# A change to a kernel

A Trainium2 kernel in raw Bass. Each change is traced through the code before it is run; then its result is given, and at the end why.

## The inputs

From the reference program:

~~~python
D_MODEL = 1024
BATCH = 1
SEQ = 128
DEPTH = 2
DEC_BATCH = 1
DEC_SEQ = 512
PAST_LEN = 128
GRID_W = 64
D_MIX = D_MODEL
D_ATTN = D_MIX // 2
D_CONV = D_MIX - D_ATTN
N_HEADS = 4
HEAD_DIM = D_ATTN // (2 * N_HEADS)
V_DIM = 2 * HEAD_DIM
CONV_W = 3
D_FF = 2816
ROPE_BASE = 10000.0
EPS = 1e-6
Q_BLOCK = 128
N_MOD = 6
D_IN = 3 * D_ATTN + 3 * D_CONV
SPLITS = (D_ATTN, 2 * D_ATTN, 3 * D_ATTN, 3 * D_ATTN + D_CONV, 3 * D_ATTN + 2 * D_CONV)
kernel_name = 'hybrid_diffattn_shortconv_dit_step'
_drawn_inputs = setup_inputs
def setup_inputs(seed: int = 0) -> dict:
    key = jax.random.key(seed)
    ks = jax.random.split(key, 24)
    f32 = jnp.float32
    nrm = lambda k, shape, s: jax.random.normal(k, shape, f32) * s
    return {
        'x_prompt': nrm(ks[0], (BATCH, SEQ, D_MODEL), 1.0),
        'x_sample': nrm(ks[1], (DEC_BATCH, DEC_SEQ, D_MODEL), 1.0),
        'cache_k': nrm(ks[2], (DEC_BATCH, DEPTH, PAST_LEN, N_HEADS, 2, HEAD_DIM), 1.0),
        'cache_v': nrm(ks[3], (DEC_BATCH, DEPTH, PAST_LEN, N_HEADS, V_DIM), 1.0),
        'c': nrm(ks[4], (DEC_BATCH, D_MODEL), 1.0),
        'c_ctx': nrm(ks[5], (D_MODEL,), 1.0),
        'w_mod': nrm(ks[6], (DEPTH, D_MODEL, N_MOD * D_MODEL), D_MODEL ** -0.5),
        'b_mod': nrm(ks[7], (DEPTH, N_MOD * D_MODEL), 0.02),
        'norm1_g': 1.0 + nrm(ks[8], (DEPTH, D_MODEL), 0.02),
        'w_in': nrm(ks[9], (DEPTH, D_MODEL, D_IN), D_MODEL ** -0.5),
        'q_norm_g': 1.0 + nrm(ks[10], (DEPTH, HEAD_DIM), 0.02),
        'k_norm_g': 1.0 + nrm(ks[11], (DEPTH, HEAD_DIM), 0.02),
        'lambda_q1': nrm(ks[12], (DEPTH, HEAD_DIM), 0.1),
        'lambda_k1': nrm(ks[13], (DEPTH, HEAD_DIM), 0.1),
        'lambda_q2': nrm(ks[14], (DEPTH, HEAD_DIM), 0.1),
        'lambda_k2': nrm(ks[15], (DEPTH, HEAD_DIM), 0.1),
        'subln_g': 1.0 + nrm(ks[16], (DEPTH, V_DIM), 0.02),
        'conv_w': nrm(ks[17], (DEPTH, CONV_W, D_CONV), CONV_W ** -0.5),
        'conv_norm_g': 1.0 + nrm(ks[18], (DEPTH, D_CONV), 0.02),
        'w_out': nrm(ks[19], (DEPTH, D_MIX, D_MODEL), D_MIX ** -0.5),
        'norm2_g': 1.0 + nrm(ks[20], (DEPTH, D_MODEL), 0.02),
        'w_up': nrm(ks[21], (DEPTH, D_MODEL, 2 * D_FF), D_MODEL ** -0.5),
        'ffn_conv_w': nrm(ks[22], (DEPTH, CONV_W, 2 * D_FF), CONV_W ** -0.5),
        'w_down': nrm(ks[23], (DEPTH, D_FF, D_MODEL), D_FF ** -0.5),
    }
def setup_inputs(seed=0):
    import zlib
    import numpy as np
    out = dict(_drawn_inputs(seed))
    spreads = {}
    factors = {'norm1_g': 2.932,
     'q_norm_g': 8.0,
     'lambda_q1': 3.171,
     'lambda_q2': 4.166,
     'lambda_k2': 5.615,
     'subln_g': 6.35,
     'conv_norm_g': 5.401,
     'norm2_g': 3.163}
    for name, (base, spread) in spreads.items():
        noise = np.random.default_rng([zlib.crc32(name.encode()), seed]).standard_normal(out[name].shape)
        drawn = base * np.exp(spread * noise) if base else spread * noise
        out[name] = __import__('jax').numpy.asarray(drawn.astype(out[name].dtype))
    for name, factor in factors.items():
        out[name] = (out[name] * factor).astype(out[name].dtype)
    return out
~~~

## The kernel

This version passes the check below. Parts that the changes do not touch are left out, as marked.

~~~python
import math
from contextlib import ExitStack
import concourse.bass as bass
import numpy as np
from concourse import mybir
F32 = mybir.dt.float32
F32R = mybir.dt.float32r
ALU = mybir.AluOpType
ACT = mybir.ActivationFunctionType
AX = mybir.AxisListType
ds = bass.ds
P = 128
D = 1024
KT = D // P
DEPTH = 2
SEQ, DEC, PAST = 128, 512, 128
NH, HD, VD = 4, 64, 128
# ... lines 18 to 22 left out
SCALE = HD ** -0.5
T = 644
HALF = T // 2
C_PROMPT, C_SAMPLE = 1, 130
TOK_TILES = [C_PROMPT] + [C_SAMPLE + P * i for i in range(DEC // P)]
NT = len(TOK_TILES)
# ... lines 29 to 33 left out
B_SUM, C_SUM = 6, 400
N_KEY = PAST + DEC
TILE_SEQ = [0] + [1] * (DEC // P)
K_PROMPT, K_PAST, K_SAMPLE = 0, SEQ, SEQ + PAST
UC = 256
SLOT = KT * UC
# ... lines 40 to 44 left out
N_SPLIT = 54
SPLIT_SLOT = N_SPLIT // 2
# ... lines 47 to 53 stand in the diff
LAG = 3
QUAD = 32
# ... lines 56 to 78 left out
V_BMOD, V_N1, V_N2, V_CONV, V_CNG, V_SUB, V_FFN = 0, 48, 56, 64, 76, 80, 128
V_FT = 2 * FF // P
V_N = V_FFN + 3 * V_FT
ROUNDS = NH * NT
HALVES = 24
N_SMALL = 15
YT_BANKS = [2, 3, 6, 7, 0, 1, 4, 5, 2, 3]
# ... lines 86 to 93 stand in the diff
                norm2_g, w_up, ffn_conv_w, w_down, ident_in, rope_in, y_prompt, y_sample, new_k, new_v):
    ctx = ExitStack()
    with ctx:
        def sb(name, shape, dt=F32, scope=None):
            return (scope or ctx).enter_context(nc.sbuf_tensor(name, shape, dt))
# ... lines 99 to 107 stand in the diff
        rms5 = sb("rms5", [P, NT])
        ssq = sb("ssq", [P, T])
        sq = sb("sq", [P, T])
        diag = sq
        tmp = sb("tmp", [P, 2, T])
        ident = sb("ident", [P, P])
        ones = sb("ones", [P, P])
        junk = sb("junk", [P, VD])
# ... lines 116 to 130 stand in the diff
        mx = sb("mx", [P, 2, 2])
        nbias = sb("nbias", [P, 2, 2])
        sums = sb("sums", [P, 2, 2])
        rec = sb("rec", [P, 2, 2])
# ... lines 135 to 149 left out
        xin = sb("xin", [P, NT, D], scope=stage)
# ... lines 151 to 165 left out
        crow = sb("crow", [P, P], scope=setup)
# ... lines 167 to 170 left out
        ps = ctx.enter_context(nc.psum_tensor("ps", [P, 8, 512], F32))
        scores = ps[:, 2:5, :].rearrange("p b n -> p (b n)")
        probsT = ps[:, 5:7, :].rearrange("p b n -> p (b n)")
        tmp_t = tmp[:, :, :].rearrange("p a n -> p (a n)")[:, 0:KT * P].rearrange("p (k n) -> p k n", n=P)
        tmp_h = tmp[:, :, :].rearrange("p a (b n) -> p (a b) n", n=HALF)
# ... lines 176 to 181 stand in the diff
        mod_used = sem("mod_used")
        row_read, modT_full, mod_ready = sem("row_read"), sem("modT_full"), sem("mod_ready")
        c_in, small_in, ffn_in, x_in, kv_in, out_done = (
            sem(s) for s in ("c_in", "small_in", "ffn_in", "x_in", "kv_in", "out_done"))
        bank3_first = sem("bank3_first")
        sq_added, y_out = sem("sq_added"), sem("y_out")
        const_ready, silu_c, setup_full, setup_read = (sem("const_ready"), sem("silu_c"), sem("setup_full"),
                                                       sem("setup_read"))
        lam_ready, lam_exp, cT_ready = sem("lam_ready"), sem("lam_exp"), sem("cT_ready")
        xT_full, xT_read = sem("xT_full"), sem("xT_read")
        x_ready, sq_ready, ssq_ready = sem("x_ready"), sem("sq_ready"), sem("ssq_ready")
        stat_full, rms_ready = sem("stat_full"), sem("rms_ready")
        sum_ready = sem("sum_ready")
        diag_ready, rb_full = sem("diag_ready"), sem("rb_full")
        tmp_ready, hh_ready, h_ready = sem("tmp_ready"), sem("hh_ready"), sem("h_ready")
        qkv_full, qkv_read, qsq_ready, qsum_ready, qrms_ready, qk_ready, qkT_full, qkT_read, v_ready = (
            sem(s) for s in ("qkv_full", "qkv_read", "qsq_ready", "qsum_ready", "qrms_ready", "qk_ready",
                             "qkT_full", "qkT_read", "v_ready"))
        nk_out = sem("nk_out")
        conv_full, cg_read, xb_read = sem("conv_full"), sem("cg_read"), sem("xb_read")
        qk_full, max_ready, exp_done, a_ready, aT_full, aT_ready, pv_full, o_read = (
            sem(s) for s in ("qk_full", "max_ready", "exp_done", "a_ready", "aT_full", "aT_ready", "pv_full",
                             "o_read"))
        orms_ready, on_ready, oT_full, oT_hi, oT_read, mix_ready = (
            sem(s) for s in ("orms_ready", "on_ready", "oT_full", "oT_hi", "oT_read", "mix_ready"))
        out_full = sem("out_full")
        up_read, taps_ready, silu_ready, gm_ready, gh_ready, g_ready = (
            sem(s) for s in ("up_read", "taps_ready", "silu_ready", "gm_ready", "gh_ready", "g_ready"))
        dn_read = sem("dn_read")
        yT_full, yT_read = sem("yT_full"), sem("yT_read")
        block = ctx.enter_context(nc.Block())
        def done(l, n):
# ... lines 214 to 219 stand in the diff
        w_out_v = w_out.rearrange("l (t p) n -> p (l t) n", p=P)
        w_up_v = w_up.rearrange("l (t p) n -> p (l t) n", p=P)
        w_down_v = w_down.rearrange("l (t p) n -> p (l t) n", p=P)
        w_mod_v = w_mod.rearrange("l (t p) n -> p (l t) n", p=P)
        @block.sync
        def _(sp):
            def load(b, src, t0, tiles, cols, width):
                hf = tiles // 2
                dst = raw[:, b, 0:tiles * width].rearrange("p (t n) -> p t n", n=width)
# ... lines 229 to 240 stand in the diff
                def free_of_mod(k):
                    sp.wait_ge(mod_used, l * MOD_LAYER + (MOD_PRE + k))
                def split_unit(n):
                    if n < C_U + 6:
                        if n < C_U:
                            col = n * UC
                        else:
                            pair, kind = divmod(n - C_U, 3)
                            col = 3 * D_ATTN + D_CONV * (1, 2, 0)[kind] + pair * UC
                        load(n % 2, w_in_v, l * KT, KT, col, UC)
                    else:
                        load(n % 2, w_out_v, l * KT, KT, (n - O_U) * UC, UC)
                def up_unit(b, j):
                    dst = raw[:, b, :].rearrange("p (s t n) -> p s t n", s=2, n=P)
                    for s in range(2):
                        sp.dma_start(dst[:, s, :, :], w_up_v[:, ds(l * KT, KT), ds(s * FF + j * P, P)]
                                     ).then_inc(raw_full[b], 16)
# ... lines 258 to 266 stand in the diff
                    kind, n = ORDER[l][r]
                    if kind == "mod":
# ... lines 269 to 280 left out
                for i in range(0, CHUNKS[0] // 2 - 2):
                    for b in range(2):
                        sp.wait_ge(split_full[b], l * SPLIT_SLOT + ((UP_U[0] + 2) // 2 + 2) + i)
# ... lines 284 to 309 left out
            for j in range(2 * NT):
                kh, t = divmod(j, NT)
                sp.wait_ge(yT_read, j + 1)
                dst = y_prompt[0] if t == 0 else y_sample[0, (t - 1) * P:t * P, :]
# ... lines 314 to 316 left out
        def _(pool):
# ... lines 318 to 321 left out
            for l in range(DEPTH):
                pool.wait_ge(stat_full, 3 * l + 1)
                pool.dma_start(kc[:, :], ck[:, ds(l, 1), :].rearrange("p a n -> p (a n)")).then_inc(kv_in, 16)
                pool.dma_start(v[:, 1, :], cv[:, ds(l, 1), :].rearrange("p a n -> p (a n)")).then_inc(kv_in, 16)
                pool.wait_ge(qk_ready, 2 * NT * l + NT + 1)
                pool.dma_start(nk[:, ds(l, 1), :].rearrange("p a n -> p (a n)"), qn[:, 0, :]).then_inc(nk_out, 16)
                pool.wait_ge(v_ready, NT * l + 1)
                pool.dma_start(nv[:, ds(l, 1), :].rearrange("p a n -> p (a n)"), v[:, 0, :]).then_inc(out_done, 16)
# ... lines 330 to 334 left out
        def _(pe):
            mm = nc.tensor.matmul
            def gemm(out, b, kt, width, col, mov_hi, mov_lo):
                wh = w_hi[:, b, 0:kt * width].rearrange("p (t n) -> p t n", n=width)
                wl = w_lo[:, b, 0:kt * width].rearrange("p (t n) -> p t n", n=width)
                for k in range(kt):
                    mm(out, wh[:, k, col:col + P], mov_hi(k), start=k == 0, stop=False)
                    mm(out, wh[:, k, col:col + P], mov_lo(k), start=False, stop=False)
# ... lines 343 to 355 stand in the diff
                        ins = mm(ps[QUAD * q:QUAD * (q + 1), mod_bank(l, h), u * UC:(u + 1) * UC], cT[:, k, :],
                                 wu[:, k, :], start=part == 0, stop=part == 1)
                ins.then_inc(mod_used, 1)
            def mod_turn(l, h):
                if l is None:
                    pe.wait_ge(row_read, h + 1)
                else:
                    pe.wait_ge(row_read, MOD_LAYER_G * l + h + (MOD_PRE_G + 1))
                for t in range(4):
                    ins = nc.tensor.transpose(ps[:, mod_bank(l, h), t * P:(t + 1) * P],
                                              mod_row[:, t * P:(t + 1) * P], ident[:, :])
                ins.then_inc(modT_full, 1)
            def stat(l, which):
                pe.wait_ge(ssq_ready, 3 * l + (1 + which))
                for last, part in enumerate((ssq, sq)):
                    if last and which != 1:
                        pe.wait_ge(sq_ready, 16 * l + KT * (1 + which // 2))
                    for t in range(NT):
                        c0 = C_SUM + NT * last + t
                        ins = mm(ps[:, B_SUM, c0:c0 + 1], part[:, TOK_TILES[t]:TOK_TILES[t] + P], ones[:, 0:1],
                                 start=True, stop=True)
                ins.then_inc(stat_full, 1)
            def spread(l, which):
                for t, off, n, h, p0 in TILE_CUTS:
                    if off == 0:
                        pe.wait_ge(diag_ready, 3 * NT * l + (NT * which + t + 1))
                    ins = mm(ps[:, B_RMS[which][h], p0:p0 + n], ones[:, :], diag[:, t * P + off:t * P + off + n],
                             start=True, stop=True)
                    if off + n == P:
                        ins.then_inc(rb_full, 1)
            pe.sem_inc(unit_done[0], 1)
# ... lines 387 to 393 stand in the diff
                    if k >= 3:
                        pe.wait_ge(xT_read, k - 2)
                    for t in range(4):
                        ins = nc.tensor.transpose(ps[:, bank, t * P:(t + 1) * P], xin[:, 1 + t, k * P:(k + 1) * P],
                                                  ident[:, :])
# ... lines 399 to 436 stand in the diff
                    wl = w_lo[:, b, :].rearrange("p (t n) -> p t n", n=UC)
                    out = ps[:, t, c0:c0 + UC]
# ... lines 439 to 722 left out
        def _(act):
            A = nc.scalar.activation
            def rows(l, h):
                act.wait_ge(mod_used, 2 * h + 2 if l is None else MOD_LAYER * l + (MOD_PRE + 2 * h + 2))
                if l is None and h:
                    act.wait_ge(modT_full, h)
                A(mod_row[:, :], ps[:, mod_bank(l, h), :], ACT.Copy).then_inc(row_read, 1)
            act.wait_ge(const_ready, 1)
# ... lines 731 to 738 stand in the diff
            small = [(rope[:, :, :, :], rope_in)]
            for src, r0, n in ((b_mod, V_BMOD, 48), (norm1_g, V_N1, KT), (norm2_g, V_N2, KT),
                               (conv_norm_g, V_CNG, 4), (subln_g, V_SUB, 1)):
# ... lines 742 to 748 left out
            for dst, src in small:
                act.dma_start(dst, src).then_inc(small_in, 16)
            for l in range(DEPTH):
# ... lines 752 to 787 stand in the diff
                                             TILE_SEQ[t])], 0)
                        if t == 3 and k == 3:
                            rows(l, 0)
                def qk_copy(n):
                    bank = 5 if n == 0 else 5 + (n - 1) % NT % 2
                    if n == 0:
                        dst = kT[:, :, K_PAST:K_PAST + P]
                    elif n <= NT:
                        dst = qT[:, :, (n - 1) * P:n * P]
                    else:
                        t = n - 1 - NT
                        c0 = K_PROMPT if t == 0 else K_SAMPLE + (t - 1) * P
                        dst = kT[:, :, c0:c0 + P]
                    act.wait_ge(qkT_full, 11 * l + (n + 1))
                    A(dst, ps[:, bank, :].rearrange("p (s n) -> p s n", n=P), ACT.Copy).then_inc(qkT_read, 1)
# ... lines 803 to 840 left out
                for i in range(HALVES):
# ... lines 842 to 856 left out
                    if i < ROUNDS:
# ... lines 858 to 862 left out
                        for s in range(2):
                            ins = A(probs[:, i % 2, s, 0:w], scores[:, s * N_KEY:s * N_KEY + w], ACT.Exp,
                                    bias=nbias[:, i % 2, s:s + 1], scale=SCALE,
                                    accum_out=sums[:, i % 2, s:s + 1])
                        ins.then_inc(exp_done, 1)
                    if 2 <= i < ROUNDS + 2:
# ... lines 869 to 873 left out
                        if r == ROUNDS - 1:
                            act.drain()
                            A(ssq_o[:, :], ssq_o[:, :], ACT.Sqrt, bias=eps[:, :], scale=1.0 / VD
                              ).then_inc(orms_ready, 1)
                for t in range(NT):
# ... lines 879 to 885 stand in the diff
                for h in range(2):
                    for k in range(4):
# ... lines 888 to 892 left out
                def square(k, i=None):
                    act.wait_ge(x_ready, at(16 * l + (KT + k + 1), i, 2))
                    kx = at(k % KT * T, i, 2 * T)
                    A(sq[:, :], xf[:, ds(kx, T)] if i is not None else xf[:, kx:kx + T], ACT.Square
                      ).then_inc(sq_ready, 1)
# ... lines 898 to 913 left out
                def up_post(c, b, i, j, nxt_size):
# ... lines 915 to 920 left out
                    A(ub[:, :, :].rearrange("p s (h n) -> p (s h) n", h=2), both, ACT.Copy)
# ... lines 922 to 928 stand in the diff
                    act.wait_ge(taps_ready, at(22 * l + (gate + 1), i, 2))
                    A(cen[:, 0, :], cen[:, 0, :], ACT.Silu).then_inc(silu_ready, 1)
                    act.wait_ge(gm_ready, at(22 * l + (gate + 1), i, 2))
                    A(g_hi[:, j * T:(j + 1) * T] if i is None else g_hi[:, ds(i * (2 * T) + j * T, T)],
                      gt[:, :], ACT.Copy).then_inc(gh_ready, 1)
# ... lines 934 to 956 left out
            for j in range(2 * NT):
                act.wait_ge(yT_full, j + 1)
                kh, t = divmod(j, NT)
                A(xin[:, t, kh * 512:(kh + 1) * 512], ps[:, YT_BANKS[j], :], ACT.Copy).then_inc(yT_read, 1)
        @block.vector
        def _(dve):
            V = nc.vector
            def mod_post(l, h):
                dve.wait_ge(modT_full, h + 1 if l is None else MOD_LAYER_G * l + (MOD_PRE_G + h + 1))
                vec = h // 2 if l is None else (h // 2 + 2) % NMOD
                c0 = vec * KT + 4 * (h % 2)
# ... lines 968 to 974 stand in the diff
                V.tensor_reduce(half, ps[:, mod_bank(l, h), :].rearrange("p (t q m) -> p t m q", q=4, m=QUAD)[
                    :, :, 0:2, :], axis=AX.X, op=ALU.add)
                dve.drain()
                V.tensor_tensor(half, half, bias.unsqueeze(2).broadcast_to([P, 4, 2]), ALU.add
                                ).then_inc(mod_ready, 1)
            V.memset(crow[:, :], 0.0)
            dve.drain()
# ... lines 982 to 986 left out
            dve.drain()
            dve.sem_inc(const_ready, 1)
            for b in range(2):
                dve.sem_inc(split_full[b], 1)
# ... lines 991 to 1008 stand in the diff
            dve.wait_ge(setup_full, 4)
            V.tensor_copy(lamb[:, :, :, :].rearrange("p a l n -> p (a l n)"), ps[:, 4, :]).then_inc(setup_read, 1)
            dve.wait_ge(setup_full, 5)
            V.tensor_copy(qkg[:, :, :, :].rearrange("p a l n -> p (a l n)"), ps[:, 5, 0:256]
                          ).then_inc(setup_read, 1)
            dve.drain()
# ... lines 1015 to 1020 left out
            dve.drain()
            V.tensor_reduce(lam_s[:, :], lamp[:, :, :, :].rearrange("p a l n -> p (a l) n"), axis=AX.X, op=ALU.add
                            ).then_inc(lam_ready, 1)
            dve.wait_ge(lam_exp, 1)
            V.tensor_tensor(neglam[:, :], lam_s[:, DEPTH:2 * DEPTH], lam_s[:, 0:DEPTH], ALU.subtract)
            dve.drain()
            for l in range(DEPTH):
# ... lines 1028 to 1074 stand in the diff
                    for i in range(KT + LAG):
                        if i < KT:
                            if i >= count:
                                dve.drain()
# ... lines 1079 to 1084 left out
                        if i >= LAG:
                            k = i - LAG
                            dve.wait_ge(hh_ready, NORMED * l + (base + k + 1))
                            for c, m, p0, s, h, ph in segs:
                                ins = V.scalar_tensor_tensor(
                                    out=h_lo[:, k, c:c + m], in0=slots[:, k % count, p0:p0 + m],
                                    scalar=modv[:, vec, k, s:s + 1], in1=h_hi[:, k, c:c + m].bitcast(F32),
# ... lines 1092 to 1111 stand in the diff
                            return ap.rearrange("p (a m n) -> p a m n", m=2, n=16)[:, :, m, :]
                        V.tensor_tensor(member(rope_q[:, a, 1, :, :].rearrange("p t n -> p (t n)"), m),
# ... lines 1114 to 1122 left out
                for p in range(3):
# ... lines 1124 to 1126 left out
                    for t in range(NT if p < 2 else 0):
# ... lines 1128 to 1138 left out
                        dve.drain()
                        V.tensor_tensor(groups(q), groups(q),
                                        st8[:, n % 2, :].unsqueeze(2).broadcast_to([P, 8, HD]), ALU.mult)
                        dve.drain()
                        if t < NT - 1:
# ... lines 1144 to 1150 stand in the diff
                                        rope_q[:, p, 0, t - 1, :].unsqueeze(1).broadcast_to([P, 8, HD]), ALU.mult)
                        for m in range(2):
# ... lines 1153 to 1157 left out
                        dve.drain()
                        V.tensor_tensor(qn[:, t, :], rt[:, 0, :], rt[:, 1, :], ALU.add).then_inc(qk_ready, 1)
# ... lines 1160 to 1162 left out
                for i in range(HALVES):
                    unit, tile, h = i // 4, (i % 4) // 2, i % 2
                    pair, kind = divmod(unit, 3)
                    if 1 <= i < ROUNDS + 1:
                        r = (i - 1) % 2
                        w = P if (i - 1) % NT == 0 else N_KEY
# ... lines 1169 to 1175 stand in the diff
                                               scalar=rec[:, r, 1:2], in1=probs[:, r, 0, 0:w], op0=ALU.mult,
                                               op1=ALU.add).then_inc(a_ready, 1)
                    if i == ROUNDS + 2:
                        dve.wait_ge(orms_ready, l + 1)
                        V.reciprocal(ssq_o[:, :], ssq_o[:, :])
                        dve.drain()
                        V.tensor_tensor(o[:, :, :], o[:, :, :],
                                        ssq_o[:, :].unsqueeze(2).broadcast_to([P, ROUNDS, VD]),
                                        ALU.mult).then_inc(on_ready, 1)
# ... lines 1185 to 1191 left out
                    if kind == 1:
                        dve.wait_ge(cg_read, 8 * l + (4 * pair + i % 4 + 1))
                        V.tensor_tensor(z[:, cols], ps[:, h, 0:HALF], z[:, cols], ALU.mult).then_inc(xb_read, 1)
# ... lines 1195 to 1201 stand in the diff
                                dve.drain()
                                V.scalar_tensor_tensor(out=tap[:, tile, 1:T - 1], in0=z[:, off:off + T - 2],
                                                       scalar=cw(j), in1=tap[:, tile, 1:T - 1], op0=ALU.mult,
                                                       op1=ALU.add)
                            dve.drain()
                    elif kind == 2:
# ... lines 1208 to 1210 left out
                        if h:
                            dve.drain()
                            if k == 0:
                                V.tensor_tensor(ssq[:, :], y[:, k, :], y[:, k, :], ALU.mult)
                            else:
                                ins = V.tensor_tensor(sq[:, :], y[:, k, :], y[:, k, :], ALU.mult)
                                if k == 3:
                                    ins.then_inc(ssq_ready, 1)
                                dve.drain()
                                if k < 3:
                                    V.tensor_tensor(ssq[:, :], ssq[:, :], sq[:, :], ALU.add)
                                    dve.drain()
                    if i < ROUNDS:
# ... lines 1224 to 1227 left out
                        dve.drain()
                        V.tensor_scalar(nbias[:, i % 2, :], mx[:, i % 2, :], -SCALE, None, ALU.mult
                                        ).then_inc(max_ready, 1)
                    if i % 4 == 0 and unit:
                        split_lo(C_U + unit + 1)
                for t in range(NT):
                    c0 = TOK_TILES[t]
# ... lines 1235 to 1241 stand in the diff
                        reciprocals(1)
                split_lo(C_U + 7)
                for h in range(2):
                    dve.wait_ge(rb_full, 3 * NT * l + (NT + (NT if h else 3)))
                    segs = [(c0, n, p0) for c0, n, hf, p0, s in PIECES if hf == h]
                    for i in range(4 + LAG):
# ... lines 1248 to 1254 stand in the diff
                        if i >= LAG:
                            k = i - LAG
# ... lines 1257 to 1261 left out
                    dve.drain()
# ... lines 1263 to 1302 left out
                def up_post(c, b, i, j, nxt_size):
# ... lines 1304 to 1307 left out
                    for tap_i, off in ((0, 0), (2, 2)):
                        for s in range(2):
# ... lines 1310 to 1316 stand in the diff
                    ins.then_inc(taps_ready, 1)
                    if i is None:
                        split_lo(n + 2, i, nxt_size)
                    dve.wait_ge(silu_ready, at(22 * l + (gate + 1), i, 2))
                    V.tensor_tensor(gt[:, :], cen[:, 0, :], cen[:, 1, :], ALU.mult).then_inc(gm_ready, 1)
                    dve.wait_ge(gh_ready, at(22 * l + (gate + 1), i, 2))
                    dst, hi = ((g_lo[:, j * T:(j + 1) * T], g_hi[:, j * T:(j + 1) * T]) if i is None else
                               (g_lo[:, ds(i * (2 * T) + j * T, T)], g_hi[:, ds(i * (2 * T) + j * T, T)]))
                    V.tensor_tensor(dst, gt[:, :], hi.bitcast(F32), ALU.subtract).then_inc(g_ready, 1)
# ... lines 1326 to 1384 left out
~~~

## The check

Each version is built for the chip and then run in the instruction-level simulator with its race detector on. The run must end, and the outputs must be finite and agree with the reference within bounds. A version can fail by a data race, a semaphore race, a deadlock, NaN or inf, wrong values, a read of memory that it has not written, or a refusal by the build. The simulator fills memory that was never written with NaN and refuses most reads of bytes that still belong to an earlier tile. The race detector takes semaphore waits and drains, with what follows from them, as order. Queue order serves between TensorE's matmuls and transposes, except in the row-tile case below; on another engine it does not order a compute instruction's write after an earlier compute instruction's read, whatever the distance. It also counts as data races, when nothing orders them, two engines on one PSUM bank and 32-partition quadrant, reads included; two matmuls from different row tiles of one tiling mode into one bank and quadrant; and two Pool instructions in which different Q7 cores both read or both write the same 16 partitions, the cores being counted from each operand's start partition. A wait on an engine's compute instruction covers its earlier compute instructions. Most reads of SBUF or PSUM bytes last written under another tensor's name are refused, padding included.

## Change 1, to the kernel above

~~~diff
--- before.py
+++ after.py
@@ -47,7 +47,7 @@
 MOD_PRE = 8
 MOD_LAYER = 24
 RAW_SLOT = (N_SPLIT + MOD_LAYER) // 2
-RAW_PRE = MOD_PRE // 2
+RAW_PRE = 0
 MOD_PRE_G, MOD_LAYER_G = MOD_PRE // 2, MOD_LAYER // 2
 NORM1, MIXN, NORM2 = NT * KT, 2 * 4, 2 * KT
 NORMED = NORM1 + MIXN + NORM2
@@ -86,8 +86,9 @@
 YT_WAITS = {0: 4, 4: 7, NT: KT}
 OT_BANKS = [2, 3, 4, 0, 1]
 MOD_BANK = 7
+PRE_BANKS = [7, 0, 1, 2]
 def mod_bank(l, h):
-    return MOD_BANK - (h % 2) if l is None else MOD_BANK
+    return PRE_BANKS[h] if l is None else MOD_BANK
 LAM_INIT = [0.8 - 0.6 * math.exp(-0.3 * i) for i in range(DEPTH)]
 def hybrid_step(nc, x_prompt, x_sample, cache_k, cache_v, c_sample, c_ctx, w_mod, b_mod, norm1_g, w_in, q_norm_g,
                 k_norm_g, lambda_q1, lambda_k1, lambda_q2, lambda_k2, subln_g, conv_w, conv_norm_g, w_out,
@@ -99,9 +100,14 @@
         def sem(name):
             return ctx.enter_context(nc.semaphore(name))
         x = sb("x", [P, KT, T])
+        early = ExitStack()
+        pre_h = sb("pre_h", [P, MOD_PRE // 2, SLOT], scope=early)
+        early.close()
         h_hi = sb("h_hi", [P, KT, T], F32R)
         h_lo = sb("h_lo", [P, KT, T], F32R)
         raw = sb("raw", [P, 2, SLOT])
+        pre_w = sb("pre_w", [P, MOD_PRE // 2, SLOT], scope=early)
+        early.close()
         w_hi = sb("w_hi", [P, 2, SLOT], F32R)
         w_lo = sb("w_lo", [P, 2, SLOT], F32R)
         aT = sb("aT", [P, N_KEY])
@@ -116,15 +122,12 @@
         rope = sb("rope", [P, 2, 4, HD])
         rope_q = sb("rope_q", [P, 2, 2, 4, HD])
         vecs = sb("vecs", [P, DEPTH, V_N])
-        vl = sb("vl", [P, V_N])
         modv = sb("modv", [P, NMOD, KT, 2])
         gain = sb("gain", [P, KT, 2])
         cT = sb("cT", [P, KT, QUAD])
         mod_row = sb("mod_row", [P, 2 * UC])
         qkg = sb("qkg", [P, 2, DEPTH, HD])
-        qkg_l = sb("qkg_l", [P, 2, HD])
         neglam = sb("neglam", [P, DEPTH])
-        neglam_l = sb("neglam_l", [P, 1])
         lam_s = sb("lam_s", [P, 4])
         eps = sb("eps", [P, 1])
         st8 = sb("st8", [P, 2, 8])
@@ -176,6 +179,7 @@
         xf = x[:, :, :].rearrange("p t n -> p (t n)")
         mf = modv[:, :, :, :].rearrange("p v t s -> p (v t s)")
         raw_full = [sem("raw_full0"), sem("raw_full1")]
+        pre_full = [sem("pre_full%d" % u) for u in range(MOD_PRE)]
         hi_done = [sem("hi_done0"), sem("hi_done1")]
         split_full = [sem("split_full0"), sem("split_full1")]
         unit_done = [sem("unit_done0"), sem("unit_done1")]
@@ -214,6 +218,8 @@
             return 1 + l * SPLIT_SLOT + n // 2 + 1
         def usable(l, n):
             return l * SPLIT_SLOT + n // 2 + 2
+        def pre_unit(u):
+            return pre_w[:, u, :] if u < MOD_PRE // 2 else pre_h[:, u - MOD_PRE // 2, :]
         def landed(l, r):
             return 32 * (RAW_PRE + 1) + l * (32 * RAW_SLOT) + 32 * (r // 2)
         w_in_v = w_in.rearrange("l (t p) n -> p (l t) n", p=P)
@@ -229,12 +235,21 @@
                 for s in range(2):
                     sp.dma_start(dst[:, s * hf:(s + 1) * hf, :],
                                  src[:, ds(t0 + s * hf, hf), ds(cols, width)]).then_inc(raw_full[b], 16)
-            for u in range(MOD_PRE):
-                if u >= 2:
-                    sp.wait_ge(mod_used, u - 1)
-                load(u % 2, w_mod_v, 0, KT, u * UC, UC)
-            sp.wait_ge(mod_used, MOD_PRE - 1)
+            def pre_load(u):
+                dst = pre_unit(u).rearrange("p (t n) -> p t n", n=UC)
+                for s in range(2):
+                    sp.dma_start(dst[:, s * 4:(s + 1) * 4, :], w_mod_v[:, s * 4:(s + 1) * 4, u * UC:(u + 1) * UC]
+                                 ).then_inc(pre_full[u], 16)
+            sp.dma_start(xin[:, 0, :], x_prompt[0]).then_inc(x_in, 16)
+            sp.dma_start(xin[:, 1:NT, :], x_sample[0].rearrange("(t p) n -> p t n", p=P)).then_inc(x_in, 16)
+            for u in range(4):
+                pre_load(u)
             load(0, w_in_v, 0, KT, 0, UC)
+            for u in range(4, 6):
+                pre_load(u)
+            load(1, w_in_v, 0, KT, UC, UC)
+            for u in range(6, MOD_PRE):
+                pre_load(u)
             for l in range(DEPTH):
                 def free_of_split(n):
                     sp.wait_ge(split_full[n % 2], usable(l, n))
@@ -258,9 +273,9 @@
                 def mod_unit(j, slot):
                     layer, unit = (l, j + 8) if j < 16 else (l + 1, j - 16)
                     load(slot, w_mod_v, layer * KT, KT, unit * UC, UC)
-                sp.wait_ge(mod_used, l * MOD_LAYER + MOD_PRE)
-                sp.wait_ge(split_full[1], l * SPLIT_SLOT + 1)
-                split_unit(1)
+                if l:
+                    sp.wait_ge(split_full[1], l * SPLIT_SLOT + 1)
+                    split_unit(1)
                 for r in range(2, len(ORDER[l])):
                     before, j = ORDER[l][r - 2]
                     free_of_split(j) if before == "split" else free_of_mod(j + 1)
@@ -343,13 +358,14 @@
                     ins = mm(out, wl[:, k, col:col + P], mov_hi(k), start=False, stop=k == kt - 1)
                 return ins
             def mod_sum(l, h, u, b, landed_at):
-                pe.wait_ge(raw_full[b], landed_at)
-                if u == 0:
-                    if l is not None:
+                if l is None:
+                    pe.wait_ge(pre_full[2 * h + u], 32)
+                    wu = pre_unit(2 * h + u).rearrange("p (t n) -> p t n", n=UC)
+                else:
+                    pe.wait_ge(raw_full[b], landed_at)
+                    wu = raw[:, b, :].rearrange("p (t n) -> p t n", n=UC)
+                    if u == 0:
                         pe.wait_ge(mod_ready, MOD_LAYER_G * l + h + MOD_PRE_G)
-                    elif h > 1:
-                        pe.wait_ge(mod_ready, h - 1)
-                wu = raw[:, b, :].rearrange("p (t n) -> p t n", n=UC)
                 for part in range(2):
                     for q in range(4):
                         k = 4 * part + q
@@ -387,7 +403,7 @@
             pe.sem_inc(unit_done[1], 1)
             def pre_sum(h):
                 for u in range(2):
-                    mod_sum(None, h, u, u, 32 * (h + 1))
+                    mod_sum(None, h, u, None, None)
             def x_sample(ks):
                 for k in ks:
                     bank = (2 + k) % 5
@@ -399,38 +415,38 @@
                     ins.then_inc(xT_full, 1)
             pe.wait_ge(c_in, 48)
             pe.wait_ge(silu_c, 1)
-            nc.tensor.transpose(ps[:, 0, 0:P], crow[:, :], ident[:, :]).then_inc(setup_full, 1)
-            pe.wait_ge(cT_ready, 1)
-            pre_sum(0)
+            nc.tensor.transpose(ps[:, 7, 0:P], crow[:, :], ident[:, :]).then_inc(setup_full, 1)
             pe.wait_ge(x_in, 32)
-            pe.wait_ge(setup_read, 1)
             for j in range(2):
                 for t in range(4):
                     ins = nc.tensor.transpose(ps[:, j, t * P:(t + 1) * P],
                                               xin[:, 0, (4 * j + t) * P:(4 * j + t + 1) * P], ident[:, :])
                 ins.then_inc(xT_full, 1)
+            x_sample(range(0, KT))
+            pe.wait_ge(cT_ready, 1)
+            pre_sum(0)
             mod_turn(None, 0)
-            pre_sum(1)
             pe.wait_ge(small_in, 16 * N_SMALL)
             pe.wait_ge(ffn_in, 64)
+            pe.wait_ge(xT_read, 2 + KT)
             for l in range(DEPTH):
                 for r in range(3):
                     ins = nc.tensor.transpose(ps[:, 2 + l, r * P:(r + 1) * P], vrow[:, l, r, :], ident[:, :])
                 ins.then_inc(setup_full, 1)
             mm(ps[:, 4, :], ones[0:1, :], brow[0:1, 0:512], start=True, stop=True).then_inc(setup_full, 1)
             mm(ps[:, 5, 0:256], ones[0:1, :], brow[0:1, 512:768], start=True, stop=True).then_inc(setup_full, 1)
+            pre_sum(1)
             mod_turn(None, 1)
             pe.wait_ge(setup_read, 5)
-            x_sample(range(0, 3))
-            pre_sum(2)
-            x_sample(range(3, 5))
-            mod_turn(None, 2)
-            x_sample(range(5, KT))
-            pre_sum(3)
-            mod_turn(None, 3)
+            stat(0, 0)
+            spread(0, 0)
+            for h in range(2, 4):
+                pre_sum(h)
+                mod_turn(None, h)
             for l in range(DEPTH):
-                stat(l, 0)
-                spread(l, 0)
+                if l:
+                    stat(l, 0)
+                    spread(l, 0)
                 def qkv_unit(b, t, c0, signal, follow=False):
                     col = TOK_TILES[t]
                     wh = w_hi[:, b, :].rearrange("p (t n) -> p t n", n=UC)
@@ -731,8 +747,6 @@
             act.dma_start(crow[0:KT, :], c_ctx.rearrange("(t n) -> t n", n=P)).then_inc(c_in, 16)
             act.dma_start(crow[KT:2 * KT, :], c_sample.rearrange("b (t n) -> (b t) n", n=P)).then_inc(c_in, 16)
             act.dma_start(ident[:, :], ident_in).then_inc(c_in, 16)
-            act.dma_start(xin[:, 0, :], x_prompt[0]).then_inc(x_in, 16)
-            act.dma_start(xin[:, 1:NT, :], x_sample[0].rearrange("(t p) n -> p t n", p=P)).then_inc(x_in, 16)
             act.wait_ge(c_in, 48)
             A(crow[:, :], crow[:, :], ACT.Silu).then_inc(silu_c, 1)
             act.wait_ge(const_ready, 2)
@@ -752,36 +766,42 @@
                 fr = ffn_conv_w[l].rearrange("w (t n) -> (w t) n", n=P)
                 act.dma_start(vrow[:, l, 1, :], fr[0:P, :]).then_inc(ffn_in, 16)
                 act.dma_start(vrow[0:3 * V_FT - P, l, 2, :], fr[P:3 * V_FT, :]).then_inc(ffn_in, 16)
-            for h in range(2):
-                rows(None, h)
-            act.wait_ge(lam_ready, 1)
-            A(lam_s[:, :], lam_s[:, :], ACT.Exp).then_inc(lam_exp, 1)
             for k in range(KT):
-                if k in (2, 5):
-                    rows(None, 2 + k // 5)
                 act.wait_ge(xT_read, k + 3)
                 if 2 <= k < KT - 1:
                     act.wait_ge(sq_added, k - 1)
                 A(sq[:, :] if k == KT - 1 else tmp[:, k % 2, :], x[:, k, :], ACT.Square).then_inc(sq_ready, 1)
+            rows(None, 0)
+            act.wait_ge(lam_ready, 1)
+            A(lam_s[:, :], lam_s[:, :], ACT.Exp).then_inc(lam_exp, 1)
+            rows(None, 1)
+            def rms_of(l, which, scale):
+                act.wait_ge(sum_ready, 3 * l + (1 + which))
+                A(rms5[:, :], rms5[:, :], ACT.Sqrt, bias=eps[:, :], scale=scale).then_inc(rms_ready, 1)
+            rms_of(0, 0, 1.0 / D)
             def split_hi_of(l, n, i=None, size=SLOT):
                 b = n % 2
                 act.wait_ge(raw_full[b], at(landed(l, raw_of(l, n)), i, 32))
                 act.wait_ge(unit_done[b], at(l * SPLIT_SLOT + (n // 2 + 1), i))
                 A(w_hi[:, b, 0:size], raw[:, b, 0:size], ACT.Copy).then_inc(hi_done[b], 1)
+            act.wait_ge(mod_used, MOD_PRE // 2)
             split_hi_of(0, 0)
+            rows(None, 2)
+            split_hi_of(0, 1)
+            rows(None, 3)
             for l in range(DEPTH):
                 def split_hi(n, i=None, size=SLOT):
                     split_hi_of(l, n, i, size)
                 def rms(which, scale):
-                    act.wait_ge(sum_ready, 3 * l + (1 + which))
-                    A(rms5[:, :], rms5[:, :], ACT.Sqrt, bias=eps[:, :], scale=scale).then_inc(rms_ready, 1)
+                    rms_of(l, which, scale)
                 def norm_hi(base, k, dst_src, vec):
                     act.wait_ge(tmp_ready, NORMED * l + (base + k + 1))
                     for dst, src, s in dst_src:
                         ins = A(dst, src, ACT.Identity, bias=modv[:, vec, k, s:s + 1])
                     ins.then_inc(hh_ready, 1)
-                rms(0, 1.0 / D)
-                split_hi(1)
+                if l:
+                    rms(0, 1.0 / D)
+                    split_hi(1)
                 for t in range(NT):
                     for k in range(KT):
                         norm_hi(t * KT, k, [(h_hi[:, k, TOK_TILES[t]:TOK_TILES[t] + P], tmp_t[:, k, :],
@@ -879,7 +899,7 @@
                     c0 = TOK_TILES[t]
                     act.wait_ge(oT_full, NT * l + (t + 1))
                     A(h_hi[:, 0:4, c0:c0 + P], ps[:, OT_BANKS[t], :].rearrange("p (s n) -> p s n", n=P), ACT.Copy,
-                      scale=vl[:, V_SUB:V_SUB + 1]).then_inc(oT_hi, 1)
+                      scale=vecs[:, l, V_SUB:V_SUB + 1]).then_inc(oT_hi, 1)
                     if t == 2:
                         rms(1, 1.0 / D_CONV)
                 split_hi(C_U + 7)
@@ -922,7 +942,7 @@
                     for s in range(2):
                         w = V_FFN + V_FT + s * (V_FT // 2) + gate
                         ins = A(cen[:, s, :].rearrange("p (h n) -> p h n", h=2), both[:, 2 * s:2 * s + 2, :],
-                                ACT.Copy, scale=vl[:, w:w + 1] if i is None else vl[:, ds(i * 2 + w, 1)])
+                                ACT.Copy, scale=vecs[:, l, w:w + 1] if i is None else vecs[:, l, ds(i * 2 + w, 1)])
                     ins.then_inc(up_read, 1)
                     if i is None:
                         split_hi(n + 2, i, nxt_size)
@@ -968,7 +988,7 @@
                 if l is None:
                     bias = vecs[:, 0, V_BMOD + c0:V_BMOD + c0 + 4]
                 elif h < 8:
-                    bias = vl[:, V_BMOD + c0:V_BMOD + c0 + 4]
+                    bias = vecs[:, l, V_BMOD + c0:V_BMOD + c0 + 4]
                 else:
                     bias = vecs[:, l + 1, V_BMOD + c0:V_BMOD + c0 + 4]
                 half = modv[:, vec, 4 * (h % 2):4 * (h % 2) + 4, :]
@@ -991,18 +1011,30 @@
             dve.sem_inc(up_read, 2)
             dve.sem_inc(dn_read, 2)
             dve.sem_inc(x_ready, KT)
-            for buf in (x, h_hi, h_lo):
-                for a, e in ((0, 1), (C_SAMPLE - 1, C_SAMPLE), (T - 2, T)):
-                    V.memset(buf[:, :, a:e] if buf is x else buf[:, :, a:e].bitcast(F32), 0.0)
+            for a, e in ((0, 1), (C_SAMPLE - 1, C_SAMPLE), (T - 2, T)):
+                V.memset(x[:, :, a:e], 0.0)
+            V.memset(ssq[:, :], 0.0)
             dve.wait_ge(setup_full, 1)
             V.tensor_copy(cT[:, :, 0:2].rearrange("p t s -> p s t"),
-                          ps[:, 0, 0:2 * KT].rearrange("p (s t) -> p s t", s=2)).then_inc(setup_read, 1)
+                          ps[:, 7, 0:2 * KT].rearrange("p (s t) -> p s t", s=2)).then_inc(setup_read, 1)
             dve.drain()
             dve.sem_inc(cT_ready, 1)
             for j in range(2):
                 dve.wait_ge(xT_full, j + 1)
                 V.tensor_copy(x[:, 4 * j:4 * j + 4, C_PROMPT:C_PROMPT + SEQ],
                               ps[:, j, :].rearrange("p (t n) -> p t n", n=P)).then_inc(xT_read, 1)
+            def x_copies(ks):
+                for k in ks:
+                    dve.wait_ge(xT_full, k + 3)
+                    V.tensor_copy(x[:, k, C_SAMPLE:C_SAMPLE + DEC], ps[:, (2 + k) % 5, :]).then_inc(xT_read, 1)
+            def x_squares(ks):
+                for k in ks:
+                    dve.wait_ge(sq_ready, k + 1)
+                    dve.drain()
+                    V.tensor_tensor(ssq[:, :], ssq[:, :], tmp[:, k % 2, :], ALU.add).then_inc(
+                        ssq_ready if k == KT - 2 else sq_added, 1)
+            x_copies(range(0, KT))
+            x_squares(range(0, KT - 1))
             for l in range(DEPTH):
                 dve.wait_ge(setup_full, 2 + l)
                 V.tensor_copy(vecs[:, l, :], ps[:, 2 + l, 0:V_N]).then_inc(setup_read, 1)
@@ -1028,47 +1060,38 @@
                 V.tensor_scalar(neglam[:, l:l + 1], neglam[:, l:l + 1], -LAM_INIT[l], None, ALU.add)
             for h in range(2):
                 mod_post(None, h)
-            V.memset(ssq[:, :], 0.0)
-            def x_copies(ks):
-                for k in ks:
-                    dve.wait_ge(xT_full, k + 3)
-                    V.tensor_copy(x[:, k, C_SAMPLE:C_SAMPLE + DEC], ps[:, (2 + k) % 5, :]).then_inc(xT_read, 1)
-            def x_squares(ks):
-                for k in ks:
-                    dve.wait_ge(sq_ready, k + 1)
-                    dve.drain()
-                    V.tensor_tensor(ssq[:, :], ssq[:, :], tmp[:, k % 2, :], ALU.add).then_inc(
-                        ssq_ready if k == KT - 2 else sq_added, 1)
-            x_copies(range(0, 5))
-            mod_post(None, 2)
-            x_copies(range(5, KT))
-            x_squares(range(0, 3))
-            x_squares(range(3, 5))
-            mod_post(None, 3)
-            x_squares(range(5, KT - 1))
+            def reciprocals_of(l, which):
+                dve.wait_ge(stat_full, 3 * l + (1 + which))
+                V.tensor_reduce(rms5[:, :], ps[:, B_SUM, C_SUM:C_SUM + 2 * NT].rearrange(
+                    "p (a t) -> p t a", a=2), axis=AX.X, op=ALU.add).then_inc(sum_ready, 1)
+                dve.wait_ge(rms_ready, 3 * l + (1 + which))
+                V.reciprocal(rms5[:, :], rms5[:, :])
+                dve.drain()
+                for t in range(NT):
+                    V.tensor_scalar(diag[:, t * P:(t + 1) * P], ident[:, :], rms5[:, t:t + 1], None, ALU.mult
+                                    ).then_inc(diag_ready, 1)
+            reciprocals_of(0, 0)
             def split_lo_of(l, n, i=None, size=SLOT):
                 b = n % 2
                 dve.wait_ge(hi_done[b], at(l * SPLIT_SLOT + (n // 2 + 1), i))
                 V.tensor_tensor(w_lo[:, b, 0:size], raw[:, b, 0:size], w_hi[:, b, 0:size].bitcast(F32),
                                 ALU.subtract).then_inc(split_full[b], 1)
             split_lo_of(0, 0)
+            mod_post(None, 2)
+            split_lo_of(0, 1)
+            mod_post(None, 3)
+            for buf in (h_hi, h_lo):
+                for a, e in ((0, 1), (C_SAMPLE - 1, C_SAMPLE), (T - 2, T)):
+                    V.memset(buf[:, :, a:e].bitcast(F32), 0.0)
             for l in range(DEPTH):
                 def split_lo(n, i=None, size=SLOT):
                     split_lo_of(l, n, i, size)
                 def gains(vec, gain_col):
                     V.scalar_tensor_tensor(out=gain[:, :, :], in0=modv[:, vec + 1, :, :], scalar=1.0,
-                                           in1=vl[:, gain_col:gain_col + KT].unsqueeze(2).broadcast_to([P, KT, 2]),
+                                           in1=vecs[:, l, gain_col:gain_col + KT].unsqueeze(2).broadcast_to([P, KT, 2]),
                                            op0=ALU.add, op1=ALU.mult)
                 def reciprocals(which):
-                    dve.wait_ge(stat_full, 3 * l + (1 + which))
-                    V.tensor_reduce(rms5[:, :], ps[:, B_SUM, C_SUM:C_SUM + 2 * NT].rearrange(
-                        "p (a t) -> p t a", a=2), axis=AX.X, op=ALU.add).then_inc(sum_ready, 1)
-                    dve.wait_ge(rms_ready, 3 * l + (1 + which))
-                    V.reciprocal(rms5[:, :], rms5[:, :])
-                    dve.drain()
-                    for t in range(NT):
-                        V.tensor_scalar(diag[:, t * P:(t + 1) * P], ident[:, :], rms5[:, t:t + 1], None, ALU.mult
-                                        ).then_inc(diag_ready, 1)
+                    reciprocals_of(l, which)
                 def norm_part(which, vec, base, t, slots, segs):
                     dve.wait_ge(rb_full, 3 * NT * l + (NT * which + t + 1))
                     count = slots.shape[1]
@@ -1092,20 +1115,19 @@
                                     op0=ALU.add, op1=ALU.subtract)
                             ins.then_inc(h_ready, 1)
                     dve.drain()
-                V.tensor_copy(vl[:, :], vecs[:, :, :].rearrange("p l n -> p (l n)")[:, ds(l * V_N, V_N)])
-                V.tensor_copy(qkg_l[:, :, :], qkg[:, :, ds(l, 1), :].rearrange("p a l n -> p a (l n)"))
-                V.tensor_copy(neglam_l[:, :], neglam[:, ds(l, 1)])
                 dve.drain()
                 gains(0, V_N1)
-                reciprocals(0)
-                split_lo(1)
+                dve.drain()
+                if l:
+                    reciprocals(0)
+                    split_lo(1)
                 for t in range(NT):
                     norm_part(0, 0, t * KT, 2 if t < 2 else 4, tmp_t, [(TOK_TILES[t] + off, n, off, TILE_SEQ[t], h, p0)
                                                        for tile, off, n, h, p0 in TILE_CUTS if tile == t])
                     if t == 3:
                         mod_post(l, 0)
                 for a in range(2):
-                    g4 = qkg_l[:, a, :].unsqueeze(1).broadcast_to([P, 4, HD])
+                    g4 = qkg[:, a, l, :].unsqueeze(1).broadcast_to([P, 4, HD])
                     V.tensor_tensor(rope_q[:, a, 0, :, :], rope[:, 0, :, :], g4, ALU.mult)
                     for m in range(2):
                         def member(ap, m):
@@ -1144,7 +1166,7 @@
                             group_sums(n + 1)
                         if t == 0:
                             V.tensor_tensor(groups(qn[:, 0, :]), groups(q),
-                                            qkg_l[:, p, :].unsqueeze(1).broadcast_to([P, 8, HD]), ALU.mult
+                                            qkg[:, p, l, :].unsqueeze(1).broadcast_to([P, 8, HD]), ALU.mult
                                             ).then_inc(qk_ready, 1)
                             continue
                         V.tensor_tensor(groups(rt[:, 0, :]), groups(q),
@@ -1169,7 +1191,7 @@
                         dve.wait_ge(exp_done, ROUNDS * l + i)
                         V.reciprocal(rec[:, r, :], sums[:, r, :])
                         dve.drain()
-                        V.tensor_tensor(rec[:, r, 1:2], rec[:, r, 1:2], neglam_l[:, :], ALU.mult)
+                        V.tensor_tensor(rec[:, r, 1:2], rec[:, r, 1:2], neglam[:, l:l + 1], ALU.mult)
                         V.tensor_scalar(probs[:, r, 0, 0:w], probs[:, r, 0, 0:w], rec[:, r, 0:1], None, ALU.mult)
                         dve.drain()
                         V.scalar_tensor_tensor(out=probs[:, r, 0, 0:w], in0=probs[:, r, 1, 0:w],
@@ -1195,7 +1217,7 @@
                         if h:
                             def cw(j):
                                 w = V_CONV + 4 * j + 2 * pair + tile
-                                return vl[:, w:w + 1]
+                                return vecs[:, l, w:w + 1]
                             dve.drain()
                             V.tensor_scalar(tap[:, tile, :], z, cw(1), None, ALU.mult)
                             for j, off in ((0, 0), (2, 2)):
@@ -1235,7 +1257,7 @@
                     dve.wait_ge(oT_hi, NT * l + (t + 1))
                     V.scalar_tensor_tensor(out=h_lo[:, 0:4, c0:c0 + P],
                                            in0=ps[:, OT_BANKS[t], :].rearrange("p (s n) -> p s n", n=P),
-                                           scalar=vl[:, V_SUB:V_SUB + 1],
+                                           scalar=vecs[:, l, V_SUB:V_SUB + 1],
                                            in1=h_hi[:, 0:4, c0:c0 + P].bitcast(F32),
                                            op0=ALU.mult, op1=ALU.subtract).then_inc(oT_read, 1)
                     if t == 2:
@@ -1248,7 +1270,7 @@
                         if i < 4:
                             for c0, n, p0 in segs:
                                 ins = V.scalar_tensor_tensor(out=tmp_h[:, i, p0:p0 + n], in0=y[:, i, c0:c0 + n],
-                                                             scalar=vl[:, V_CNG + i:V_CNG + i + 1],
+                                                             scalar=vecs[:, l, V_CNG + i:V_CNG + i + 1],
                                                              in1=ps[:, B_RMS[1][h], p0:p0 + n],
                                                              op0=ALU.mult, op1=ALU.mult)
                             ins.then_inc(tmp_ready, 1)
@@ -1310,7 +1332,7 @@
                             w = V_FFN + tap_i * V_FT + s * (V_FT // 2) + gate
                             ins = V.scalar_tensor_tensor(
                                 out=cen[:, s, 1:T - 1], in0=ub[:, s, off:off + T - 2],
-                                scalar=vl[:, w:w + 1] if i is None else vl[:, ds(i * 2 + w, 1)],
+                                scalar=vecs[:, l, w:w + 1] if i is None else vecs[:, l, ds(i * 2 + w, 1)],
                                 in1=cen[:, s, 1:T - 1], op0=ALU.mult, op1=ALU.add)
                         if tap_i == 0:
                             dve.drain()
~~~

### Trace

1. The hunks, in order.
- `RAW_PRE = 0` alters `landed`. `PRE_BANKS = [7,0,1,2]` alters `mod_bank(None, h)`.
- `pre_h` and `pre_w` are allocated in `early` and closed at once, under `h_hi`/`h_lo` and under `w_hi`/`w_lo`. `vl`, `qkg_l`, `neglam_l` go. Eight `pre_full` semaphores and `pre_unit` appear.
- SP: xin loads, eight `pre_load`s and the raw loads for units 0 and 1 go out with no waits. The `mod_used` wait before `split_unit(1)` goes.
- PE: `mod_sum(None, ...)` reads `pre_unit`; the prologue is reordered; `stat(0,0)` and `spread(0,0)` come before `pre_sum(2)`.
- ACT: squares first, then rows, rms, two splits. Scales come from `vecs`.
- DVE: x copies and squares come before the setup copies; reciprocals, splits and the `h_hi`/`h_lo` memsets are moved; `vecs`/`qkg`/`neglam` are used directly.

2. Overlays in bytes per partition. SLOT = 8*256 = 2048 elements, 8192 B. `pre_h` is 4*8192 = 32768 B; `h_hi` and `h_lo` are 8*644*4 = 20608 B each, 41216 B together, so `pre_h` stays inside them and does not reach `raw`. `pre_w` is 32768 B, and `w_hi` plus `w_lo` is 2*16384 = 32768 B, an exact cover. Units 0, 1, 2, 3 lie on `w_hi[0]`, `w_hi[1]`, `w_lo[0]`, `w_lo[1]`. No space is added.

3. Is `w_hi` overwritten while PE reads `pre_w`? ACT has `act.wait_ge(mod_used, MOD_PRE // 2)`, 4, before `split_hi_of(0, 0)`. Each `mod_sum` adds 1, so 4 means units 0 to 3 have been read, and PE took `pre_full[u]` at 32 first. DVE writes `w_lo[0]` after `hi_done[0]` ≥ 1, and `w_lo[1]` after `hi_done[1]` ≥ 1, both later than that ACT wait. Full slots are rewritten under the new names before reads.

4. Does a write to `h_hi`/`h_lo` hit `pre_h` early? The pad memsets come after `mod_post(None, 3)`, which waits `modT_full` ≥ 4. That increment is on PE after `pre_sum(3)`, covering units 4 to 7. ACT writes `h_hi` only after `tmp_ready`, a later DVE increment. Pads 0, 129, 642 and 643 are memset; columns 1..128 and 130..641 are written by the norm. No `h` byte stays under the name `pre_h` on the columns used. PE reads them after `h_ready`, later on DVE than the memsets.

5. Raw counts. `landed(0,0)` = `landed(0,1)` = 32; each raw load gives 2*16. `split_full[0]` starts at 1 and reaches 2 with `split_lo_of(0,0)`; SP for r = 2 wants `usable(0,0)` = 2. Each `pre_full[u]` reaches exactly 32, and x_in is waited at its full 32, so no partial count is used.

6. Layer 1 slot 1: the dropped wait was `mod_used` ≥ 32. The kept wait is `split_full[1]` ≥ 27+1 = 28, all 27 odd splits of layer 0. If the last tenant of raw slot 1 is a split unit, this suffices. `ORDER` and the tail loads are left out; the chunk loop printed after `ORDER` waits on `split_full` only, which suits a tail of split units. Not decided further.

7. PSUM, x stage. The crow transpose uses bank 7, read by DVE before `cT_ready`. Prompt uses banks 0, 1; sample k uses (2+k)%5: k=0→2, k=3→0 with `xT_read` ≥ 1, k=4→1 with ≥ 2, k=5→2 with ≥ 3 (sample 0 is the third read), k=7→4 with ≥ 5 (sample 2 is the fifth). Correct. Setup writes to banks 2 to 5 come after `xT_read` ≥ 10.

8. PSUM, mod stage. `pre_sum(0)` goes to bank 7 after `cT_ready`. `pre_sum(1)` goes to bank 0, free since `xT_read` ≥ 10. `pre_sum(2)` in bank 1 follows the same wait, and `pre_sum(3)` in bank 2 follows `setup_read` ≥ 5. Each `mod_turn` waits `row_read` ≥ h+1 before rewriting its bank, and DVE waits `modT_full`. Layer 0's qkv writes banks 0 to 4 after `h_ready`, later on DVE than `mod_post(None, 3)`. `mod_sum(0, 0)` in bank 7 waits `mod_ready` ≥ 4. `B_RMS` is left out; qkv's use of 0..4 and `C_SUM` = 400 above HALF = 322 suggest 5 and 6, and bank 5 is released by `setup_read` ≥ 5.

9. Is there a cycle? PE does the x transposes with DVE copies. ACT's squares need `xT_read` k+3 (at most 10) and `sq_added` k-1 (at most 5 of 6). DVE's squares need `sq_ready` k+1. Neither side needs the mod chain. ACT `rows(None,0)` then needs `mod_used` 2, supplied by PE. PE waits small_in and ffn_in, issued by ACT before its squares. PE gives `setup_full` 5 before `pre_sum(1)`; DVE gives `lam_ready`; ACT reads row 1; PE turns it. DVE takes `mod_post` 0 and 1, then `stat_full` 1; ACT takes `sum_ready` 1; PE's spread takes `diag_ready` 1..5. The tail alternates: `mod_used` 6, `row_read` 3, `modT_full` 3, then 8, 4, 4. `split_lo_of(0,1)` needs ACT's split after `rows(None,2)`, which needs nothing later from DVE. It closes without a cycle.

10. Pool loads `kc` and `v` after `stat_full` ≥ 1, and these may lie on setup or xin bytes. Before, `ssq_ready` followed the lambda arithmetic; now it precedes it. Could DVE still be reading lambda data? `stat(0,0)` follows `mod_turn(None,1)`, which needs `row_read` ≥ 2, and ACT gives that after `lam_ready` ≥ 1, the reduce over `lamp`. The chain holds by this other route. The xin and vrow transposes are also earlier on PE.

11. Same-engine neighbours. The `ssq` memset is separated from the first add by a drain. `mod_row` is reused after `modT_full` ≥ h. DVE writes `diag` (= `sq`) after `stat_full`. The final `mod_post` and the memsets are drained before `gains`; a new drain follows `gains`, needed for layer 0 now that `reciprocals` is skipped. ACT squares read x pads memset before the `xT_read` increments.

12. Direct operands. `vecs[:, l, w:w+1]`, `vecs[:, l, ds(i * 2 + w, 1)]`, `qkg[:, a, l, :]` and `neglam[:, l:l+1]` keep the old shapes; `l` is a Python integer. They are written once in setup, before DVE increments that later ACT work follows. `mod_sum` still multiplies F32 by F32.

13. Nothing printed breaks. The riskiest new access is the split into `w_hi` over `pre_w`, closed by `act.wait_ge(mod_used, MOD_PRE // 2)`; next is the `h` memset over `pre_h`, closed by `modT_full` ≥ 4. The residue is the unseen tail of the raw order and the unseen scopes. The forecast is a pass.

Verdict before the run: it passes the check (chance of passing: 80 in 100).

### Result

The version passed the check. It also gave the right result on a Trainium2 chip.

## Why change 1 passed

A near version failed with a data race:

~~~text
RaceCondition: Single-core race (core 0)
READ(modv) without proper synchronization with prior op WRITE(modv) which is DVE instruction #55, but this READ is only synchronized with DVE instructions through #54.
Prior Instruction I-14200 : DVE TensorTensor out=[dt.float32@modv_set+24:[[96, 128], [1, 8]]] in=[dt.float32@modv_set+24:[[96, 128], [1, 8]], dt.float32@vecs_set+12:[[520, 128], [1, 4], [0, 2]]] op=AluOpType.add  update:S[mod_ready]++1
[cut]
~~~

From that version to this one:

~~~diff
--- before.py
+++ after.py
@@ -1116,5 +1116,7 @@
                             ins.then_inc(h_ready, 1)
                     dve.drain()
+                dve.drain()
                 gains(0, V_N1)
+                dve.drain()
                 if l:
                     reciprocals(0)
~~~

The easiest break is on DVE at the head of layer 0. `mod_post(None, 3)` ends with a `V.tensor_tensor` that adds the bias into the second half of `modv` vector 1. Only small memsets of `h_hi` and `h_lo` follow, and then `gains(0, V_N1)` reads `modv[:, vec + 1, :, :]`, which is vector 1. The change deletes the three copies into `vl`, `qkg_l` and `neglam_l` but keeps the `dve.drain()` after them. That drain orders the read.

The near version lacked it. Its message names the write at `modv_set+24`, eight elements, with bias at `vecs_set+12`: vector 1 starts at element 16, its second half at 24, and c0 = 8 + 4 = 12. The read instruction is not printed; it is likely the one in `gains`.

The second drain, after `gains`, orders the write of `gain` before `norm_part`. In layer 0 the drain inside `reciprocals` used to do this, and it now runs earlier. What happens with only this drain missing: not run.

The deciding rule is in the check's text: waits and drains give order. The Trainium skill's VectorE page adds that the automatic pipeline flush does not make a same-engine read after a write safe.

The overlays hold through `act.wait_ge(mod_used, MOD_PRE // 2)` and, for `pre_h`, the fourth `modT_full`.

The trace in hindsight. The forecast was right. Step 11 decided it: it put a drain between the final `mod_post` and `gains`, and saw that the new drain after `gains` replaces the one in `reciprocals`. Step 13 ranked the overlays as riskiest; steps 3 and 4 close them with the right counts. The counts in steps 2, 5, 7 and 9 come out the same again. Step 6 rested on the left-out tail loads, and step 8 guessed `B_RMS` from `C_SUM`. Step 9 did not place the second `const_ready` increment. The pass settles these three doubts for the simulator, and the chip run gave the right result.

To carry over. When staging copies are removed or a block with an inner drain is moved earlier on VectorE, check each producer and consumer pair that becomes adjacent, here `modv` into `gains` and `gain` into `norm_part`, for a drain or wait between them.
